# A change to a kernel

A Trainium2 kernel in raw Bass. Each change is traced through the code before it is run; then its result is given, and at the end why.

## The inputs

From the reference program:

~~~python
D_MODEL = 1024
BATCH = 1
SEQ = 256
DEPTH = 2
N_A = DEPTH // 2
N_B = DEPTH - N_A
CONV_W = 3
N_HEADS = 8
HEAD_DIM = D_MODEL // N_HEADS
BLOCK = 256
TOPK = 3
Q_CHUNK = 32
ROT_DIM = HEAD_DIM // 4
ROPE_THETA = 500000.0
MEM_LEN = 256
MEM_HEADS = 4
MEM_HEAD_DIM = D_MODEL // MEM_HEADS
D_FF = ((8 * D_MODEL + 3 * 256 - 1) // (3 * 256)) * 256
EPS = 1e-6
DEPTH_2 = 1
DN_HEADS = 8
DN_HEAD_DIM = 128
DN_WIDTH = DN_HEADS * DN_HEAD_DIM
CONV_K = 5
CHUNK = 64
MLA_HEADS = 8
Q_LORA = 512
KV_LORA = 256
NOPE_DIM = 128
ROPE_DIM = 64
V_DIM = 128
QK_DIM = NOPE_DIM + ROPE_DIM
MLA_WIDTH = MLA_HEADS * V_DIM
ROPE_THETA_2 = 10000.0
Q_BLOCK = 128
N_EXPERTS = 16
CAPACITY_FACTOR = 2
D_EXPERT = 1024
N_BRANCHES = 2
N_MOD = 6
IN_SPLITS = (3 * DN_WIDTH,
             DN_WIDTH,
             2 * DN_HEADS,
             2 * DN_HEADS,
             Q_LORA,
             KV_LORA,
             ROPE_DIM,
             N_BRANCHES * D_MODEL)
N_IN = sum(IN_SPLITS)
def setup_inputs(seed=0):
    out = dict(first_inputs(seed))
    for name, value in second_inputs(seed + 1).items():
        if name != "x":
            out[name + "_2"] = value
    return out
def setup_inputs(seed=0):
    import zlib
    import numpy as np
    out = dict(_drawn_inputs(seed))
    spreads = {}
    factors = {'norm_mem': 8.0,
     'norm_memkv': 8.0,
     'norm_ffn': 3.278,
     'norm_final': 2.714,
     'kv_norm': 8.0,
     'b_mod_2': 4.165,
     'g_mix_2': 5.612,
     'a_log_2': 2.745,
     'dn_o_gain_2': 8.0,
     'q_gain_2': 8.0,
     'w_uq_2': 3.131,
     'kv_gain_2': 8.0,
     'g_ffn_2': 5.005}
    for name, (base, spread) in spreads.items():
        noise = np.random.default_rng([zlib.crc32(name.encode()), seed]).standard_normal(out[name].shape)
        drawn = base * np.exp(spread * noise) if base else spread * noise
        out[name] = __import__('jax').numpy.asarray(drawn.astype(out[name].dtype))
    for name, factor in factors.items():
        out[name] = (out[name] * factor).astype(out[name].dtype)
    return out
~~~

## The kernel

This version passes the check below. Parts that the changes do not touch are left out, as marked.

~~~python
import math
import concourse.bass as bass
import numpy as np
from concourse import mybir
ALU = mybir.AluOpType
ACT = mybir.ActivationFunctionType
F32 = mybir.dt.float32
F32R = mybir.dt.float32r
I32 = mybir.dt.int32
AX_X = mybir.AxisListType.X
P = 128
EPS = 1e-6
RING = 4
LANDED = 2 * 16
AHEAD = 2
CHUNK_W = 2048
BANK = 512
SEQ = 256
D = 1024
KT = D // P
# ... lines 21 to 42 left out
    def do(self, fn, *after):
        self.n += 1
        def run(e):
            for sem, value in after:
                e.wait_ge(sem, value)
            fn(e).then_inc(self.sem, 1)
        self.ops.append(run)
        return (self.sem, self.n)
    def raw(self, fn):
        self.ops.append(fn)
class Chain:
    def __init__(self, e, sem, base):
        self.e, self.sem, self.base, self.k = e, sem, base, 0
    def link(self, ins):
        self.k += 1
        ins.then_inc(self.sem, 1)
        self.e.wait_ge(self.sem, self.base + self.k)
# ... lines 60 to 64 left out
def build(nc, A, out):
    sbuf_at = {}
    top = [0]
    def place(name, shape, dt, offset=None):
        size = 4 * int(np.prod(shape[1:]))
        if offset is None:
            offset = top[0]
            top[0] += (size + 31) // 32 * 32
        sbuf_at[name] = offset
        return nc.alloc_sbuf_tensor_at(name, list(shape), dt, offset=BASE + offset)
    BASE = (nc.sbuf_base + 63) // 64 * 64
    S = {n: nc.alloc_semaphore(n) for n in (
        "pe_done", "act_done", "dve_done", "pool_done", "sp_done",
        "pe_chain", "act_chain", "dve_chain", "pool_chain",
        "hi_ready", "lo_ready", "chunk_used", "act_evac", "dve_evac")}
# ... lines 80 to 86 left out
    G = [sums_at[:, b * BANK:(b + 1) * BANK] for b in range(4)]
    X = [nc.alloc_psum_tensor(f"bank{b}", [P, BANK], F32) for b in range(4)]
    raw = [place(f"w_raw{s}", [P, CHUNK_W], F32) for s in range(RING)]
    whi = [place(f"w_hi{s}", [P, CHUNK_W], F32R) for s in range(RING)]
    wlo = [place(f"w_lo{s}", [P, CHUNK_W], F32R, offset=sbuf_at[f"w_raw{s}"]) for s in range(RING)]
# ... lines 92 to 98 left out
    swap1 = place("swap1", [ROT, ROT], F32)
    rope1 = place("rope1", [ROT, 2, SEQ], F32)
    rope2 = place("rope2", [P, 2, SEQ], F32)
    x = place("x", [P, TT, D], F32)
    h_hi = place("h_hi", [P, KT, SEQ], F32R)
    h_lo = place("h_lo", [P, KT, SEQ], F32R)
# ... lines 105 to 110 stand in the diff
        n = 0
        evac_a = 4
        evac_v = 4
        tiles = None
        bank = 0
    st = Stream()
    def all_used():
        return (S["chunk_used"], RING + st.n)
# ... lines 119 to 123 left out
    def finish(rows_done, rows):
        stored = nc.alloc_semaphore("stored")
        waits = [all_used(), dve_evacs(), act_evacs(), (S["pool_done"], pool.n)]
# ... lines 127 to 152 left out
    def halves(parts):
        if len(parts) == 2:
            return parts
        (dst, src), = parts
# ... lines 157 to 161 left out
    def load_chunks(n, source, base, beside=None):
        def run(e):
            def one(c, u):
# ... lines 165 to 169 left out
                if beside and c in beside:
                    beside[c](e)
            if beside:
# ... lines 173 to 184 left out
    def lo_split(e, m, slot):
# ... lines 186 to 188 left out
        e.tensor_tensor(wlo[slot][:, 0:w], raw[slot][:, 0:w], whi[slot][:, 0:w].bitcast(F32),
                        ALU.subtract).then_inc(S["lo_ready"], 1)
# ... lines 191 to 204 left out
    def first_lo_half(j):
        hs = slice(j * CHUNK_W // 2, (j + 1) * CHUNK_W // 2)
        def run(e):
            e.wait_ge(S["hi_ready"] if j else first_halves_hi, 1)
            ins = e.tensor_tensor(wlo[0][:, hs], raw[0][:, hs], whi[0][:, hs].bitcast(F32), ALU.subtract)
# ... lines 210 to 212 left out
    def gemm(n, source, pe_chunk, act_chunk=None, dve_chunk=None, ready=(), act_ready=(),
             dve_ready=(), follow=AHEAD, act_links=0, dve_links=0, banks_of=None, width=CHUNK_W,
# ... lines 215 to 224 left out
        free = [list(bank_free[(b0 + c) % RING]) for c in range(RING)]
        for c in range(max(0, n - RING), n):
            bank_free[(b0 + c) % RING] = [(evac, e0 + c + 1)]
        def run_pe(e):
            for sem, value in ready:
# ... lines 230 to 252 left out
        def runner(split, chunk, waits, sem, evbase, links, chain):
            def run(e, only=None):
                def one(c, u):
                    splits(e, c, u, split)
                    if chunk is not None:
# ... lines 258 to 261 left out
                        ch = Chain(e, chain[0], chain[1] + c * links)
                        chunk(e, c, (u + b0) % RING, ch).then_inc(sem, 1)
# ... lines 264 to 289 left out
    def chunk_in_parts(source, parts, bk=None, act_chunk=None, dve_chunk=None, act_ready=(), dve_ready=(), dve_links=0, by_dve=False, split_at=0, beside=None, apart=False, late_split=False):
# ... lines 291 to 297 left out
        free = list(bank_free[bk])
# ... lines 299 to 310 left out
        def run_last(e):
            parts[-1](e, bk, slot).then_inc(S["chunk_used"], 1)
# ... lines 313 to 319 left out
        def run_dve(e):
# ... lines 321 to 323 left out
            dve_chunk(e, 0, bk, Chain(e, S["dve_chain"], links)).then_inc(S["dve_evac"], 1)
# ... lines 325 to 347 left out
    def cols(W, width=256, first=0):
        K = W.shape[0]
        v = W.rearrange("(k p) n -> p k n", p=P)
        k = K // P
        def source(c, slot):
            return [(slot[:, 0:k * width].rearrange("p (k n) -> p k n", k=k),
                     v[:, :, bass.ds(c * width + first, width)])]
        return source
    def fm_chunk(bh, bl, width=256, kts=KT):
        fs = width // P
        def chunk(e, c, u, slot):
            by_tile = st.tiles is not None
            for f, k in ([(f, k) for k in range(kts) for f in range(fs)] if by_tile else
# ... lines 361 to 365 left out
                end = k == kts - 1 and (f == fs - 1 or not by_tile)
# ... lines 367 to 372 left out
    def tm_chunk(bh, bl, width=256, kts=KT):
        def chunk(e, c, u, slot):
            for t in range(TT):
                dst = G[u][:, t * width:(t + 1) * width]
                for k in range(kts):
                    if t == 0:
                        wait_tile(e, k)
                    xs = slice(t * P, (t + 1) * P)
                    w0, w1 = whi[slot][:, k * width:(k + 1) * width], wlo[slot][:, k * width:(k + 1) * width]
                    e.matmul(dst, bh[:, k, xs], w0, start=(k == 0), stop=False)
                    e.matmul(dst, bh[:, k, xs], w1, start=False, stop=False)
                    ins = e.matmul(dst, bl[:, k, xs], w0, start=False, stop=(k == kts - 1))
            return ins
        return chunk
# ... lines 387 to 418 left out
    def copy_fm(dst):
        flat = dst.rearrange("p k t -> p (k t)")
        return lambda e, c, u, ch: e.activation(flat[:, bass.ds(c * BANK, BANK)], G[u][:, :], ACT.Copy)
    def copy_tm(dst, width=256, first=0):
        return lambda e, c, u, ch: e.activation(
            dst[:, :, bass.ds(first + c * width, width)],
            G[u][:, 0:TT * width].rearrange("p (t n) -> p t n", t=TT), ACT.Copy)
    def add_tm(dst, width=256):
        def chunk(e, c, u, ch):
            d = dst[:, :, bass.ds(c * width, width)]
            return e.tensor_tensor(d, d, G[u][:, :].rearrange("p (t n) -> p t n", t=TT), ALU.add)
        return chunk
# ... lines 431 to 437 left out
    V1 = r
    vrow = place("vrow", [P, 3, P], F32, offset=F0 + 32832)
    def col(name, k=0):
        return vcol[:, vat[name] + k:vat[name] + k + 1]
    misc = nc.alloc_semaphore("vectors_in")
# ... lines 443 to 450 stand in the diff
        e.dma_start(x[:, :, :], A["x"][0].rearrange("(t p) d -> p t d", p=P)).then_inc(x_in, 16)
    sp.raw(load_x)
    act.raw(lambda e: e.dma_start(vrow[0:16, 0, :], A["norm_mix"].rearrange("a (k p) -> (a k) p", p=P)).then_inc(mix_in, 16))
    def load_vectors(e):
        for n_, k_ in VROWS[1:]:
# ... lines 456 to 492 left out
    def rstd_rows(src, ready, width, half=None, by_act=False):
# ... lines 494 to 496 left out
        a_ = dve.do(lambda e: e.tensor_tensor_reduce(
            out=xn[:, 0, 0:width], in0=src[:, 0, :], in1=src[:, 0, :], scale=1.0, scalar=0.0,
            op0=ALU.mult, op1=ALU.add, accum_out=ss[:, 0:1]), *ready)
        b_ = act.do(lambda e: e.activation(xn[:, 1, 0:width], src[:, 1, :], ACT.Square,
                                           accum_out=ss[:, 1:2]), *(half or ready))
# ... lines 502 to 512 left out
    def norm_rows(src, ready, half=None, by_act=False):
        rs, t = rstd_rows(src, ready, D, half, by_act)
        t0 = dve.do(lambda e: e.tensor_scalar(xn[:, 0, :], src[:, 0, :], rs[:, 0:1], None, ALU.mult), t)
        t1 = act.do(lambda e: e.activation(xn[:, 1, :], src[:, 1, :], ACT.Copy, scale=rs[:, 1:2]), t)
        return [t0, t1]
    def turn_rows(src, ready, by_pair=None):
        toks = []
        for j in range(KT // 2):
            w = list(ready) + (by_pair[j] if by_pair else []) + [t_id] + ([xfree[j]] if xfree[j] else [])
# ... lines 522 to 530 left out
    def split_features(toks, gain, free, into=None, behind=None, behind_pair=None):
        tls = []
        to_hi, to_lo = into or (h_hi, h_lo)
        for j in range(KT // 2):
            tp = toks[j]
            pair = [(2 * j + kk, X[j][:, kk * SEQ:(kk + 1) * SEQ]) for kk in range(2)]
            for k, xj in pair:
                th = act.do(lambda e, k=k, xj=xj: e.activation(to_hi[:, k, :], xj, ACT.Copy, scale=gain(k)),
                            tp, *free, *([behind[k]] if behind else []))
            for k, xj in pair:
                tl = dve.do(lambda e, k=k, xj=xj: e.scalar_tensor_tensor(
                    out=to_lo[:, k, :], in0=xj, scalar=gain(k), in1=to_hi[:, k, :].bitcast(F32),
                    op0=ALU.mult, op1=ALU.subtract), th)
            xfree[j] = tl
            tls += [tl, tl]
# ... lines 546 to 549 left out
    def split_biased(toks, gain, bias, free, whole):
# ... lines 551 to 555 left out
        def by_act(j):
            for k in (2 * j, 2 * j + 1):
                whole_at[j] = xfree[j] = act.do(lambda e, k=k: e.activation(
                    whole[:, j, k % 2, :], X[j][:, k % 2 * SEQ:(k % 2 + 1) * SEQ], ACT.Identity, bias=bias(k), scale=gain(k)), toks[j])
# ... lines 560 to 569 left out
        for j in range(KT // 2):
            tl = dve.do(lambda e, j=j: e.tensor_tensor(
                h_lo[:, 2 * j:2 * j + 2, :], whole[:, j, :, :], h_hi[:, 2 * j:2 * j + 2, :].bitcast(F32), ALU.subtract), hi_at[j])
            tls += [tl, tl]
        tiles_of[tls[-1]] = tls
        return tls[-1]
    def norm_to_features(src, ready, gain, free, vector=None):
        rows = norm_rows(src, ready)
        if vector is not None:
# ... lines 579 to 585 stand in the diff
        first_q = [0] * 2 if causal is None else [m * P for m in range(2)]
        def scores(h):
            b = h % 2
            w = list(ready(h) if callable(ready) else ready) + ([xfree[b]] if xfree[b] else []) + ([t_soft[h - 2]] if h >= 2 else [])
            tok = None
            for t_ in range(TT):
                tok = pe.do(lambda e, h=h, t_=t_, b=b: score(e, h, t_, X[b][:, t_ * SEQ:t_ * SEQ + keys_of[t_]]), *w)
                w = []
            return tok
        def softmax(h, ts):
# ... lines 596 to 599 left out
            p3 = pbuf[b]
            wfree = [t_pt[h - 2]] if h >= 2 else []
            if causal is not None:
                src = p3[:, :, :]
                tms = [dve.do(lambda e, t_=t_, n=keys_of[t_]: e.tensor_tensor(
                    p3[:, t_, 0:n], s3[:, t_, 0:n], causal[:, t_, 0:n], ALU.add), ts, *wfree, *ready) for t_ in range(TT)]
# ... lines 606 to 611 left out
            t = dve.do(lambda e: e.tensor_scalar(nb, mx, -scale, None, ALU.mult), t)
            for t_ in range(TT):
                te = act.do(lambda e, t_=t_, n=keys_of[t_]: e.activation(
                    p3[:, t_, 0:n], src[:, t_, 0:n], ACT.Exp, bias=nb[:, t_:t_ + 1], scale=scale,
# ... lines 616 to 622 left out
        def turn(h, tp):
            b = h % 2
            w = [tp] + ([xfree[2]] if xfree[2] else []) + [t_id]
            for m in range(2):
                for t_ in range(first_q[m] // P, TT):
                    tok = pe.do(lambda e, m=m, t_=t_, b=b: e.transpose(
                        X[2][:, m * SEQ + t_ * P:m * SEQ + (t_ + 1) * P],
                        pbuf[b][:, t_, m * P:(m + 1) * P], ident[:, :]), *w)
                    w = []
            t_pt[h] = tok
            w = [t_pv[h - 1]] if h >= 1 else []
            if causal is None:
                tc = act.do(lambda e: e.activation(ptbuf[:, :, :], X[2][:, :].rearrange("p (m q) -> p m q", m=2),
                                                   ACT.Copy), tok, *w)
            else:
                flat = ptbuf[:, :, :].rearrange("p m q -> p (m q)")
                for m in range(2):
                    cs = slice(m * SEQ + first_q[m], (m + 1) * SEQ)
                    tc = act.do(lambda e, cs=cs: e.activation(flat[:, cs], X[2][:, cs], ACT.Copy), tok, *w)
            xfree[2] = tc
            return tc
        def values(h, tc):
            in_G = second is not None and h % 2 == 0
            to = G[second] if in_G else X[3]
            w = [tc, *bank_free[second]] if in_G else [tc] + ([xfree[3]] if xfree[3] else [])
            for d in range(kts):
                for m in range(2):
                    f0 = (h * kts + d) * P
                    tok = pe.do(lambda e, d=d, m=m, f0=f0, q=first_q[m]: e.matmul(
                        to[:, d * SEQ + q:(d + 1) * SEQ], v[:, m, f0:f0 + P], ptbuf[:, m, q:SEQ],
                        start=(m == 0), stop=(m == 1)), *w)
# ... lines 654 to 662 stand in the diff
            else:
                xfree[3] = tl
            return tl
        tls = []
        def by_parts():
            tp = {h: softmax(h, scores(h)) for h in range(2)}
            next(parts, None)
            for h in range(heads):
                tc = turn(h, tp[h])
                if h + 2 < heads:
                    tp[h + 2] = softmax(h + 2, scores(h + 2))
                next(parts, None)
                if h == heads - 1:
                    modulate_folded(vector)
                tl = values(h, tc)
                tls.extend([tl] * kts)
            return tl
        def by_heads():
            ts = scores(0)
            tp = softmax(0, ts)
            for h in range(heads):
                if h + 1 < heads:
                    ts = scores(h + 1)
                if h == 0 and "first" in beside:
                    beside["first"]()
                if h in ahead:
                    ahead[h]()
                tc = turn(h, tp)
                if h + 1 < heads:
                    tp = softmax(h + 1, ts)
                if h in beside:
                    beside[h]()
                tl = values(h, tc)
                tls.extend([tl] * kts)
                if h in behind:
                    behind[h]()
            return tl
        tl = by_parts() if parts else by_heads()
        tiles_of[tl] = tls
        xfree[0] = xfree[1] = t_soft[heads - 1]
        return tl
    xn_rope = place("xn_rope", [P, KT, SEQ], F32, offset=sbuf_at["xn"])
# ... lines 705 to 708 left out
    pb0 = place("pb0", [P, TT, SEQ], F32, offset=F0 + 32832)
    pb1 = place("pb1", [P, TT, SEQ], F32, offset=F0 + 34880)
    ptb = place("ptb", [P, 2, SEQ], F32, offset=F0 + 38976)
# ... lines 712 to 716 left out
    causal = place("causal", [P, TT, SEQ], F32, offset=F0 + 36928)
# ... lines 718 to 731 left out
    t_z0 = pool.do(lambda e: e.memset(zT[:, :, 0:CONV1 - 1], 0.0))
# ... lines 733 to 743 left out
        free = list(bank_free[3]) + [t_cw] if j == 0 else []
# ... lines 745 to 778 left out
        free = list(bank_free[3])
# ... lines 780 to 792 left out
    t = pool.do(lambda e: e.memset(causal[:, :, :], 0.0))
    for t_ in range(TT):
        t = pool.do(lambda e, t_=t_: e.affine_select(
            out=causal[:, t_, :], in_=causal[:, t_, :], compare_op=ALU.is_ge, fill=-1e30,
# ... lines 797 to 810 left out
    first_lo_half(0)
    turned = turn_rows(xn, rows)
    unread_identity(3)
    th = split_features(turned, lambda k: col("norm_mix", k), [t_gain], behind_pair={0: lambda: first_lo_half(1)})
    first_split(1)
    t = t_swap
# ... lines 817 to 822 stand in the diff
            t = pool.do(lambda e: e.tensor_scalar(ang[:, 1, :], ang[:, 2, :], -ROUND, None, ALU.add), t)
            for part, (a_, b_) in zip((TP1, TP2, TP3), ((0, 2), (2, 3), (3, 2))):
                t = pool.do(lambda e, p_=part, b_=b_: e.tensor_scalar(ang[:, b_, :], ang[:, 1, :], -p_, None, ALU.mult), t)
                t = pool.do(lambda e, a_=a_, b_=b_: e.tensor_tensor(ang[:, b_, :], ang[:, b_, :], ang[:, a_, :], ALU.add), t)
            t = pool.do(lambda e, s_=shift: e.tensor_scalar(ang[:, 3, :], ang[:, 2, :], s_ * TWO_PI, 3.1415925, ALU.add, ALU.min), t)
            t = pool.do(lambda e, j=j, q=q: e.tensor_scalar(angles[:, 2 * j + q, :], ang[:, 3, :], -3.1415925, None, ALU.max), t)
    t_ang = t
    W = A["conv_w_in"][0]
    def copy_bc(first):
        return lambda e, c, u, ch: e.activation(bc_flat[:, (first + c) * BANK:(first + c + 1) * BANK], G[u][:, :], ACT.Copy)
    gemm(4, cols(W), fm_chunk(h_hi, h_lo), act_chunk=copy_bc(0), ready=[th])
# ... lines 834 to 841 left out
    t_vcol = xfree[0] = dve.do(lambda e: e.tensor_copy(vcol[:, 128:248], V0[:, 128:248]))
    t = act.do(lambda e: e.activation(csil[:, :], vcol[:, vat["c_2"]:vat["c_2"] + KT], ACT.Silu), t_vcol)
    t_cw = dve.do(lambda e: e.tensor_copy(cw[:, :, 32:33], csil[:, :].rearrange("p (k a) -> p k a", a=1)), t, t_cw0)
    mem_rows = norm_rows(mem, [(mem_in, 16), th], by_act=True)
    gemm(4, cols(W, first=D), fm_chunk(h_hi, h_lo), act_chunk=copy_bc(4))
    t_bc = act_evacs()
    def conv_chunk(e, c, u, ch):
        k0 = 2 * c
        z2 = zT[:, k0:k0 + 2, CONV1 - 1:PADZ]
        ch.link(e.tensor_tensor(z2, G[u][:, :].rearrange("p (k t) -> p k t", k=2), cT[:, k0:k0 + 2, :], ALU.mult))
        for w in range(CONV1):
            for k in (k0, k0 + 1):
                y = cT[:, k, :]
                wc = vcol[:, vat["conv_w"] + w * KT + k:vat["conv_w"] + w * KT + k + 1]
                if w == 0:
                    ins = e.tensor_scalar(y, zT[:, k, 0:SEQ], wc, None, ALU.mult)
                else:
                    ins = e.scalar_tensor_tensor(out=y, in0=zT[:, k, w:w + SEQ], scalar=wc, in1=y,
                                                 op0=ALU.mult, op1=ALU.add)
# ... lines 861 to 875 stand in the diff
         beside={j: mod_load(1, j) for j in range(4)})
# ... lines 877 to 883 stand in the diff
        x_ready = dve_evacs()
        rows = norm_rows(x, [x_ready])
        if l == 0:
            gemm(2, cols(W, first=D), tm_chunk(*features), act_chunk=copy_tm(vv), act_ready=[x_ready])
        else:
            gemm(1, cols(W, first=D + 512), tm_chunk(*features), act_chunk=copy_tm(vv, first=512), act_ready=[x_ready],
                 beside={0: mod_load(4, 0)})
        tx = split_features(turn_rows(xn, rows), lambda k: col("norm_mem", 8 * l + k), [all_used()], into=into)
        if l == 0:
            gemm(2, cols(W, first=D + 512), tm_chunk(*features), act_chunk=copy_tm(vv, first=512))
        else:
            gemm(1, cols(W, first=D + 768), tm_chunk(*features), act_chunk=copy_tm(vv, first=768), beside={0: mod_load(4, 1)})
        gemm(3, cols(A["mem_w_q"][l]), fm_chunk(*into), act_chunk=copy_fm(qT), ready=[tx], act_ready=[tx],
             beside={j: mod_load(4, 2 + j) for j in range(2)} if l else None,
# ... lines 898 to 900 left out
        last_queries = chunk_in_parts(cols(A["mem_w_q"][l], first=768), [fm_part(*into, f) for f in range(2)], late_split=True,
                                      act_chunk=lambda e, c, u, ch: e.activation(
                                          qT[:, 6:8, :], G[u][:, :].rearrange("p (k t) -> p k t", k=2), ACT.Copy))
        def score(e, h, t_, dst):
            for k in (2 * h, 2 * h + 1):
                ins = e.matmul(dst, qT[:, k, t_ * P:(t_ + 1) * P], key(k), start=(k == 2 * h), stop=(k == 2 * h + 1))
            return ins
        value_bank = next(b for b in ((st.bank + 3) % RING, (st.bank + 2) % RING) if b != 3)
# ... lines 909 to 915 stand in the diff
        tx = norm_to_features(x, [dve_evacs()], lambda k: col("norm_ffn", 8 * l + k), [all_used()], vector=(2, 5)[l])
        W = A["ffn_w_gu"][l].rearrange("(k p) (h n) -> p k h n", p=P, h=2)
        def source(c, slot):
            dst = slot[:, :].rearrange("p (k h n) -> p k h n", k=KT, h=2)
            return [(dst[:, :, h, :], W[:, :, h, bass.ds(c * P, P)]) for h in range(2)]
        ta = act_evacs()
        def act_silu(e, c, u, ch):
# ... lines 923 to 925 left out
        def dve_gate(e, c, u, ch):
            e.wait_ge(S["act_evac"], ea0 + c + 1)
            pr = prod_g[:, u % 2, :]
            ch.link(e.tensor_tensor(pr, silu_g[:, u % 2, :], G[u][:, SEQ:2 * SEQ], ALU.mult))
            ch.link(e.tensor_copy(a_hi[:, bass.ds(c, 1), :], pr.rearrange("p (a t) -> p a t", a=1)))
            return e.tensor_tensor(a_lo[:, bass.ds(c, 1), :], pr.rearrange("p (a t) -> p a t", a=1),
                                   a_hi[:, bass.ds(c, 1), :].bitcast(F32), ALU.subtract)
        gemm(FT, source, fm_chunk(h_hi, h_lo), act_chunk=act_silu, dve_chunk=dve_gate, dve_links=2,
             ready=[tx], act_ready=[tx], dve_ready=[tx], beside={5: load_late} if l else None)
# ... lines 935 to 940 left out
        for b in DOWN_BANKS:
            t_, hf = b // 2, b % 2
            xs = x[:, t_, hf * BANK:(hf + 1) * BANK]
            tok = dve.do(lambda e, b=b, xs=xs: e.tensor_tensor(xs, xs, G[b][:, :], ALU.add), done[b])
            bank_free[b] = [tok]
            if after_bank:
                after_bank(t_, hf, xs, tok)
            if b == 3:
                half = [tok]
        return tok, half, extra
# ... lines 951 to 953 left out
    def down(n, source, beside, held):
        n0 = down_n["n"]
        down_n["n"] += 4
        free = [list(w) for w in bank_free]
        all_gated = dve_evacs()
        def chunk(e, c, u, slot):
# ... lines 960 to 962 left out
            for kb in ([(kk, b) for b in DOWN_BANKS for kk in range(2)] if last else
# ... lines 964 to 969 left out
                for t_ in (b // 2,):
                    for hf in (b % 2,):
# ... lines 972 to 974 left out
                        xh, xl = a_hi[:, k, t_ * P:(t_ + 1) * P], a_lo[:, k, t_ * P:(t_ + 1) * P]
# ... lines 976 to 981 left out
        gemm_straight(n, source, chunk, beside, held)
        done = {b: (down_bank, 3 * (n0 // 4) + i + 1) for i, b in enumerate(DOWN_BANKS[:3])}
        done[DOWN_BANKS[3]] = all_used()
        return done
    def gemm_straight(n, source, chunk, beside, held=0):
        base = st.n
        load_chunks(n, source, base, beside)
# ... lines 989 to 994 left out
        def ahead(split, n):
# ... lines 996 to 998 left out
        act.raw(ahead(hi_split, n))
        dve.raw(ahead(lo_split, n - held))
        st.n += n
    def rope_fm(buf, tiles, tab, swap, rows, ready, tmp, first=0, between=None):
# ... lines 1003 to 1005 left out
        for j in range(n):
            kk = min(2, tiles - 2 * j)
            b = (first + j) % 4
            w = list(ready) + ([xfree[b]] if xfree[b] else [])
# ... lines 1010 to 1012 left out
            td = dve.do(lambda e, b=b, cs=cs, kk=kk: e.tensor_tensor(
                tf[:, cs].rearrange("p (k t) -> p k t", k=kk),
                X[b][0:rows, 0:kk * SEQ].rearrange("p (k t) -> p k t", k=kk),
                tab[:, 1:2, :].broadcast_to((rows, kk, SEQ)), ALU.mult), tp, t_rope, *ready)
# ... lines 1017 to 1022 left out
    mem_attention(0, h2, (h_hi, h_lo), lambda k: kT[:, k, :], 1)
# ... lines 1024 to 1028 left out
    th = split_features(turned, lambda k: col("kv_norm", k), [all_used()])
    th2 = split_features(turned, lambda k: col("norm_mix", 8 + k), [all_used()], into=h2,
                         behind=tiles_of[th])
    gemm(4, cols(A["w_kv"]), fm_chunk(h_hi, h_lo), act_chunk=copy_fm(kT), ready=[th], act_ready=[th2])
    t_k = act_evacs()
    v_first = chunk_in_parts(cols(A["w_kv"], first=D), [tm_part(h_hi, h_lo, t_) for t_ in range(TT)],
                             act_chunk=lambda e, c, u, ch: copy_tm(vv)(e, 0, u, ch))
# ... lines 1036 to 1040 left out
    gemm(3, cols(A["w_kv"], first=D + 256), tm_chunk(h_hi, h_lo), act_chunk=copy_tm(vv, first=256))
    t_memkv = split_features(turn_rows(xn, rows), lambda k: col("norm_memkv", 8 + k), [all_used()])
    gemm(4, cols(A["moba_w_q"][0]), fm_chunk(*h2), act_chunk=copy_fm(qT), ready=[th2], act_ready=[t_memkv],
         beside={j: mod_load(0, j) for j in range(4)}, folds={c: [(0, c - 1)] for c in (1, 2, 3)})
    t_q = act_evacs()
    def keys2_part(c, bk=None, late_split=False):
        return chunk_in_parts(cols(A["mem_w_kv"][1], first=c * 256), [fm_part(h_hi, h_lo, f) for f in range(2)], bk=bk,
                              late_split=late_split,
                              act_chunk=lambda e, c_, u, ch: e.activation(
                                  keys2[c // 3][:, 2 * c % 6:2 * c % 6 + 2, :], G[u][:, :].rearrange("p (k t) -> p k t", k=2), ACT.Copy))
    def values2_part(c, bk=None):
        return chunk_in_parts(cols(A["mem_w_kv"][1], first=D + c * 256), [tm_part(h_hi, h_lo, t_) for t_ in range(TT)], bk=bk,
                              act_chunk=lambda e, c_, u, ch: copy_tm(vv, first=c * 256)(e, 0, u, ch))
# ... lines 1054 to 1062 left out
        yield from keys2_part(2, bk=1, late_split=True)
        yield from keys2_part(3, bk=2)
        yield from values2_part(0, bk=0)
        yield from values2_part(1, bk=1)
    memory_side = memory_parts()
    def score1(e, h, t_, dst):
# ... lines 1069 to 1075 stand in the diff
    mem_done = [all_used(), dve_evacs(), act_evacs()]
    gt = place("gt", [P, 2, D], F32, offset=F0)
    brow = place("brow", [P, MW], F32, offset=F0 + 24576)
    gate_rows = nc.dram_tensor("gate_rows", [2, D], F32, kind="Internal").ap()
    gfin = place("gfin", [P, D], F32, offset=F0 + 36928)
    mcol = place("mcol", [P, 4, KT], F32, offset=KEEP)
# ... lines 1082 to 1136 left out
    def gained(t_, hf, xs, tok):
        hs = slice(hf * BANK, (hf + 1) * BANK)
        b = 2 * t_ + hf
        bank_free[b] = [act.do(lambda e: e.activation(G[b][:, :], xs, ACT.Square, scale=D ** -0.5, accum_out=sum_at(0, t_, hf)), tok)]
        t_y[t_, hf] = dve.do(lambda e: e.tensor_tensor(xn[:, t_, hs], xs, gfin[:, hs], ALU.mult), tok, (gfin_in, 48))
        if b != DOWN_BANKS[-1]:
            t_sums.append(act.do(lambda e: e.activation(nrow[:, t_, hs], xn[:, t_, hs], ACT.Square, scale=D ** -0.5, accum_out=sum_at(1, t_, hf)),
                                 t_y[t_, hf]))
        else:
            early = dve.do(lambda e: e.scalar_tensor_tensor(
                out=vq[:, 2:4], in0=sums[:, 0:4:2], scalar=EPS, in1=sums[:, 4:8:2], op0=ALU.mult, op1=ALU.add), *t_sums)
            t_sums.append(dve.do(lambda e: e.tensor_tensor_reduce(
                out=nrow[:, t_, hs], in0=xn[:, t_, hs], in1=xn[:, t_, hs], scale=1.0 / D, scalar=0.0,
# ... lines 1150 to 1176 left out
    th = split_biased(turned, lambda k: mcol[:, 1, k:k + 1], lambda k: mcol[:, 0, k:k + 1], [tcol, all_used()], ht4)
# ... lines 1178 to 1184 left out
    vm = place("vm", [P, TT, D], F32, offset=F0 + 24576)
# ... lines 1186 to 1237 left out
    class Conv:
# ... lines 1239 to 1255 left out
        def chunk(self, c, in_parts=False):
# ... lines 1257 to 1287 left out
            if in_parts:
                parts = [fm_part(h_hi, h_lo, f) for f in range(2)]
                if in_parts == "apart" and c < 5:
                    parts[1:] = [fm_part(h_hi, h_lo, 1, ks) for ks in (range(0, 4), range(4, 8))]
                return chunk_in_parts(self.source(c), parts, act_chunk=act_pad,
                                      dve_chunk=dve_conv, dve_links=9, dve_ready=[self.tz], apart=in_parts == "apart")
# ... lines 1294 to 1301 left out
        return chunk_in_parts(cols(Win, first=C_Z + c * 256), [tm_part(h_hi, h_lo, t_, ks_) for t_ in range(TT) for ks_ in np.array_split(range(KT), pieces // 2)],
                              act_chunk=lambda e, c_, u, ch: e.activation(
                                  zs[:, :, c * 256:(c + 1) * 256], G[u][:, :].rearrange("p (t n) -> p t n", t=TT),
                                  ACT.Copy if c < 2 else ACT.Silu),
                              act_ready=[mod_done], bk=bk)
# ... lines 1307 to 1316 left out
    gemm(3, cols(Win, first=C_CQ), fm_chunk(h_hi, h_lo), act_chunk=lat_evac, ready=[th], act_ready=[th, t_x0])
# ... lines 1318 to 1331 left out
    gemm(1, kr_source, kr_chunk, act_chunk=kr_evac, width=KT * 96)
    t_krab = act_evacs()
    sums_done = {}
    for j, (k0, k1) in enumerate(((0, 4), (4, 6))):
# ... lines 1336 to 1348 left out
    for j, (k0, k1) in enumerate(((0, 4), (4, 6))):
# ... lines 1350 to 1412 left out
    gemm(4, uq_source, uq_chunk, act_chunk=uq_evac, ready=[t_lq], act_ready=[t_l], width=4 * 384,
         beside={c: uq_rotated(c) for c in range(4)})
# ... lines 1415 to 1444 left out
    t_kz = pool.do(lambda e: e.memset(krz[0][64:128, :], 0.0), t_l)
    t_kz = pool.do(lambda e: e.memset(krz[1][0:64, :], 0.0), t_kz)
# ... lines 1447 to 1451 left out
        dve.do(lambda e, b=b, cs=cs: e.tensor_tensor(krz[b][cs, :], krr[cs, :], krt[cs, :], ALU.add), t, t_l)
    t_q = rope_fm(qr, 4, rope2, swap2, P, [t_uq, t_swap2], xn_rope)
    t_rope2 = t_q
# ... lines 1455 to 1459 left out
    t_ukv = act_evacs()
# ... lines 1461 to 1473 left out
        pool.do(lambda e, b=b, cs=cs: e.memset(blk[cs, cs], 1.0), t)
        pool.do(lambda e, b=b, cs=cs: e.memset(hal[cs, b, :], 1.0), t)
        t2 = pool.do(lambda e, b=b, cs=cs: e.memset(tri[cs, :, cs], 1.0), t)
        pool.do(lambda e, cs=cs: e.affine_select(out=id64[cs, :], in_=id64[cs, :], compare_op=ALU.not_equal,
                                                 fill=1.0, base=0, pattern=[[-1, CH]], channel_multiplier=1), t2)
        pool.do(lambda e, cs=cs: e.affine_select(out=tri[cs, 0, cs], in_=tri[cs, 0, cs], compare_op=ALU.is_ge,
                                                 fill=0.0, base=0, pattern=[[1, CH]], channel_multiplier=-1), t2)
        pool.do(lambda e, cs=cs: e.affine_select(out=tri[cs, 1, cs], in_=tri[cs, 1, cs], compare_op=ALU.is_ge,
                                                 fill=0.0, base=0, pattern=[[-1, CH]], channel_multiplier=1), t2)
# ... lines 1483 to 1565 left out
    class Group:
# ... lines 1567 to 1687 left out
        def inverse(self, bk, bfree, turn_bank, hooks, scaled_free, *free):
# ... lines 1689 to 1700 left out
            def small_mm(out_bank, lhs, rhs, *w):
                for s_ in range(NS):
                    for b in range(2):
                        cs = slice(64 * b, 64 * b + 64)
                        tok = pe.do(lambda e, cs=cs, s_=s_: e.matmul(out_bank[cs, s_ * 64:s_ * 64 + 64], lhs[cs, s_, :],
# ... lines 1706 to 1731 left out
            def scaled_keys(turned, t_):
                from_, store, b, tp = turned[t_]
                for d_ in range(2):
                    for h in range(4):
                        s_ = d_ * 8 + self.h0 + h
                        tok = act.do(lambda e, d_=d_, h=h, s_=s_: e.activation(
# ... lines 1738 to 1741 left out
            def scaled_keys_dve(turned, t_):
                from_, store, b, tp = turned[t_]
                for d_ in range(2):
                    gv = streams(ek, self.h0)[:, t_, d_, :].rearrange("p (h a) -> p h a", a=1).broadcast_to((P, 4, P))
                    tok = dve.do(lambda e, d_=d_, gv=gv: e.tensor_tensor(
# ... lines 1747 to 1750 left out
            def scaled_values(turned, t_):
                from_, store, b, tp = turned[t_]
                for c in (2 * t_, 2 * t_ + 1):
                    cs = slice(64 * (c % 2), 64 * (c % 2) + 64)
                    for d_ in range(2):
                        step = 3 - c if d_ else c
                        gv = streams(beta, self.h0)[cs, t_, d_, :].rearrange("p (h a) -> p h a", a=1).broadcast_to((64, 4, P))
                        tok = dve.do(lambda e, cs=cs, step=step, gv=gv: e.tensor_tensor(
# ... lines 1759 to 1884 left out
    def sig_tm(dst, func, first=0):
        return lambda e, c, u, ch: e.activation(
            dst[:, :, first + c * 256:first + (c + 1) * 256], G[u][:, :].rearrange("p (t n) -> p t n", t=TT), func)
    first_gat = chunk_in_parts(cols(Win, first=C_G + D), [tm_part(h_hi, h_lo, t_) for t_ in range(TT)],
# ... lines 1889 to 1894 left out
    unit_side = group[0].unit(lambda: [(st.bank + j) % RING for j in range(4)], t_rope2, split_squares=True)
# ... lines 1896 to 1912 left out
            next(unit_side)
            next(unit_side)
            next(gates_side)
            next(gates_side)
        elif h == 7:
            next(unit_side)
# ... lines 1919 to 1925 stand in the diff
    gat_ready.append(to)
    conv[0].last_silu()
    def gate_chunk(dst, col0, func, c, *free):
        gemm(1, cols(Win, first=col0 + c * 256), tm_chunk(h_hi, h_lo), act_chunk=sig_tm(dst, func, c * 256), act_ready=list(free))
    def weave(*parts):
        parts = [iter(p_) for p_ in parts]
        while parts:
            for p_ in list(parts):
                if next(p_, parts) is parts:
                    parts.remove(p_)
    def mla_out(c):
        def chunk(e, c_, u, ch):
            cs = slice(c * 256, (c + 1) * 256)
            return e.tensor_tensor(merged[:, :, cs], G[u][:, :].rearrange("p (t n) -> p t n", t=TT), gat[:, :, cs], ALU.mult)
        gemm(1, cols(A["w_o_mla_2"][0], first=c * 256), tm_chunk(a_hi, a_lo), dve_chunk=chunk,
             ready=[to] if c == 0 else [], dve_ready=[t_gat, to])
    def first_masks():
        yield from group[0].decays(X, xl, to)
        group[0].exponents(to)
        yield
        yield from group[0].masks(X, xl, to)
    xl = {b: [xfree[b]] for b in range(4)}
    first_side = first_masks()
    conv[1] = Conv(1, to, conv[0].silu[5])
    for c in range(4):
        if c:
            gate_chunk(gat, C_G + D, ACT.Sigmoid, c, to)
# ... lines 1953 to 1971 left out
    t_mla = [all_used(), dve_evacs(), act_evacs()]
# ... lines 1973 to 1991 left out
    t_multiplied = [all_used()]
# ... lines 1993 to 1999 left out
        free = [group[0].t_T, group[0].t_vb, *group[0].t_ks]
# ... lines 2001 to 2023 left out
        return chunk_in_parts(cols(Win, first=C_G + c * 256), [tm_pairs(h_hi, h_lo, pairs[a_:b_]) for a_, b_ in ((0, 5), (5, 10), (10, 16))],
                              split_at=1 if c < 3 else None, act_chunk=lambda e, c_, u, ch: sig_tm(ga, ACT.Sigmoid, c * 256)(e, 0, u, ch), act_ready=group[0].done)
# ... lines 2026 to 2046 left out
    class OutNorm:
# ... lines 2048 to 2086 left out
        def features(self, j, bk, *free):
# ... lines 2088 to 2092 left out
            k0 = self.h0 + 2 * j
# ... lines 2094 to 2097 left out
            th = act.do(lambda e: e.activation(hi, x3, ACT.Copy, scale=gain), tp)
            tl = dve.do(lambda e: e.scalar_tensor_tensor(out=lo, in0=x3, scalar=gain, in1=hi.bitcast(F32),
# ... lines 2100 to 2180 left out
    def merged_features(c, t_in):
# ... lines 2182 to 2184 left out
        th = act.do(lambda e: e.activation(h_hi[:, dsl, :], x3, ACT.Copy), tp)
        tl = dve.do(lambda e: e.tensor_tensor(h_lo[:, dsl, :], x3, h_hi[:, dsl, :].bitcast(F32), ALU.subtract), th)
# ... lines 2187 to 2210 left out
    for c in range(1, 4):
        half = chunk_in_parts(cols(A["w_o_dn_2"][0], first=c * 256),
                              [lambda e, u, slot, c=c, t=t: dn_chunk(c, (t,))(e, 0, u, slot) for t in range(TT)],
                              dve_chunk=merge(c), dve_links=1, by_dve=True, split_at=0 if c < 3 else None)
# ... lines 2215 to 2345 left out
    def residual_in(*chunks):
        for c in chunks:
            tok = pe.do(lambda e, c=c: e.matmul(G[c][:, :].rearrange("p (t n) -> p t n", t=TT), ident[:, :],
                                                x[:, :, c * 256:(c + 1) * 256], start=True, stop=False), t_x1)
        return tok
    def router_part(c):
        for t_ in range(TT):
            for k in (2 * c, 2 * c + 1):
                tok = pe.do(lambda e, t_=t_, k=k: e.matmul(
# ... lines 2355 to 2370 left out
    first_out = chunk_in_parts(cols(A["w_out_2"][0]), [out_part(range(0, 4)), out_part(range(4, 6)), out_part(range(6, 8))],
                               dve_chunk=residual(0), dve_links=1, by_dve=True, split_at=None, beside=next_experts(0))
# ... lines 2373 to 2505 left out
        dve.do(lambda e, c=c: e.tensor_copy(gtq[32 * c:32 * c + 32, :], gt[32 * c:32 * c + 32, 1, c * 256:(c + 1) * 256]), tp)
# ... lines 2507 to 2679 left out
    arrays, A = {}, {}
# ... lines 2681 to 2683 left out
        A[name] = nc.dram_tensor(f"in_{name}_dram", a.shape, mybir.dt.from_np(a.dtype), kind="ExternalInput").ap()
# ... lines 2685 to 2688 left out
~~~

## The check

Each version is built for the chip and then run in the instruction-level simulator with its race detector on. The run must end, and the outputs must be finite and agree with the reference within bounds. A version can fail by a data race, a semaphore race, a deadlock, NaN or inf, wrong values, a read of memory that it has not written, or a refusal by the build. The simulator fills memory that was never written with NaN and refuses most reads of bytes that still belong to an earlier tile.

## Change 1, to the kernel above

~~~diff
--- before.py
+++ after.py
@@ -105,6 +105,9 @@
     xn = place("xn", [P, TT, D], F32)
     a_hi = place("a_hi", [P, FT, SEQ], F32R)
     a_lo = place("a_lo", [P, FT, SEQ], F32R)
+    o_hi = place("o_hi", [P, KT, SEQ], F32R, offset=sbuf_at["a_hi"] + 128)
+    o_lo = place("o_lo", [P, KT, SEQ], F32R, offset=sbuf_at["a_lo"] - 128)
+    m_hi = place("m_hi", [P, KT, SEQ], F32R, offset=sbuf_at["a_hi"] + 8 * SEQ * 4 + 256)
     invf = place("invf", [P, 2], F32)
     F0 = top[0]
     class Stream:
@@ -443,8 +446,8 @@
     mix_in = nc.alloc_semaphore("first_gain_in")
     x_in = nc.alloc_semaphore("x_in")
     pos_in = nc.alloc_semaphore("positions_in")
-    ang = place("ang", [P, 4, SEQ], F32, offset=sbuf_at["a_hi"] + 16384)
-    pos_f = place("pos_f", [P, 2, SEQ], F32, offset=sbuf_at["a_hi"] + 20480)
+    ang = place("ang", [P, 4, SEQ], F32, offset=sbuf_at["a_hi"] + 16640)
+    pos_f = place("pos_f", [P, 2, SEQ], F32, offset=sbuf_at["a_hi"] + 20736)
     angles = place("angles", [P, 4, SEQ], F32, offset=sbuf_at["a_lo"] + 16384)
     pos_i = place("pos_i", [P, 2, SEQ], I32, offset=sbuf_at["a_lo"] + 20480)
     def load_x(e):
@@ -579,7 +582,8 @@
             for j in range(4):
                 modulate(vector, j)
         return split_features(turn_rows(xn, rows), gain, free)
-    def attention(heads, kts, scale, score, v, pbuf, ptbuf, ready, vector=None, causal=None, free=(), parts=None, second=None, beside=None, behind=None, ahead=None):
+    def attention(heads, kts, scale, score, v, pbuf, ptbuf, ready, vector=None, causal=None, free=(), parts=None, second=None, beside=None, behind=None, ahead=None, out=(o_hi, o_lo)):
+        out_hi, out_lo = out
         t_soft, t_pt, t_pv = {}, {}, {}
         sc0 = 64
         keys_of = [SEQ] * TT if causal is None else [(t_ + 1) * P for t_ in range(TT)]
@@ -654,9 +658,9 @@
                     w = []
             t_pv[h] = tok
             o3 = to[:, 0:kts * SEQ].rearrange("p (d q) -> p d q", d=kts)
-            th = act.do(lambda e: e.activation(a_hi[:, h * kts:(h + 1) * kts, :], o3, ACT.Copy), tok, *free)
-            tl = dve.do(lambda e: e.tensor_tensor(a_lo[:, h * kts:(h + 1) * kts, :], o3,
-                                                  a_hi[:, h * kts:(h + 1) * kts, :].bitcast(F32),
+            th = act.do(lambda e: e.activation(out_hi[:, h * kts:(h + 1) * kts, :], o3, ACT.Copy), tok, *free)
+            tl = dve.do(lambda e: e.tensor_tensor(out_lo[:, h * kts:(h + 1) * kts, :], o3,
+                                                  out_hi[:, h * kts:(h + 1) * kts, :].bitcast(F32),
                                                   ALU.subtract), th, *free)
             if in_G:
                 bank_free[second] = [tl]
@@ -817,6 +821,7 @@
     for j in range(2):
         tp_ = pool.do(lambda e, j=j: e.tensor_copy(pos_f[:, j, :], pos_i[:, j, :]), (pos_in, 48))
         t = pool.do(lambda e, j=j: e.tensor_scalar(ang[:, 0, :], pos_f[:, j, :], invf[:, j:j + 1], None, ALU.mult), tp_, t)
+        t_pos_read = t
         for q, shift in ((0, 0.25), (1, 0.0)):
             t = pool.do(lambda e, s_=shift: e.tensor_scalar(ang[:, 1, :], ang[:, 0, :], 1.0 / TWO_PI, s_, ALU.mult, ALU.add), t)
             t = pool.do(lambda e: e.tensor_scalar(ang[:, 2, :], ang[:, 1, :], ROUND, None, ALU.add), t)
@@ -861,15 +866,15 @@
                 ch.link_but_one(ins, last=(w, k) == (CONV1 - 1, k0 + 1))
         y2 = cT[:, k0:k0 + 2, :]
         ch.link(e.tensor_tensor(y2, y2, bT[:, k0:k0 + 2, :], ALU.mult))
-        ch.link(e.tensor_copy(a_hi[:, k0:k0 + 2, :], y2))
-        return e.tensor_tensor(a_lo[:, k0:k0 + 2, :], y2, a_hi[:, k0:k0 + 2, :].bitcast(F32), ALU.subtract)
-    h2 = (a_hi[:, 8:16, :], a_lo[:, 8:16, :])
+        ch.link(e.tensor_copy(o_hi[:, k0:k0 + 2, :], y2))
+        return e.tensor_tensor(o_lo[:, k0:k0 + 2, :], y2, o_hi[:, k0:k0 + 2, :].bitcast(F32), ALU.subtract)
+    h2 = (m_hi, a_lo[:, 8:16, :])
     keys2 = [place("keys2a", [P, 6, SEQ], F32, offset=sbuf_at["a_lo"] + 16 * SEQ * 4),
-             place("keys2b", [P, 2, SEQ], F32, offset=sbuf_at["a_hi"] + 16 * SEQ * 4)]
+             place("keys2b", [P, 2, SEQ], F32, offset=sbuf_at["m_hi"] + 8 * SEQ * 4)]
     t_memkv = split_features(turn_rows(xn, mem_rows), lambda k: col("norm_memkv", k), [t_vcol], into=h2)
     ev0 = st.evac_v
     gemm(4, cols(W, first=2 * D), fm_chunk(h_hi, h_lo), dve_chunk=conv_chunk, dve_links=9,
-         dve_ready=[t_bc, t_z0, t_vcol])
+         dve_ready=[t_bc, t_z0, t_vcol, t_pos_read])
     t_conv_out = dve_evacs()
     tiles_of[t_conv_out] = [(S["dve_evac"], ev0 + k // 2 + 1) for k in range(KT)]
     gemm(4, cols(A["mem_w_kv"][0]), fm_chunk(*h2), act_chunk=copy_fm(kT), ready=[t_memkv], act_ready=[t_conv_out],
@@ -877,7 +882,7 @@
     for j, (tab, n_) in enumerate(((rope1, ROT), (rope2, P))):
         for q in range(2):
             t_rope = act.do(lambda e, j=j, q=q, tab=tab, n_=n_: e.activation(tab[:, q, :], angles[0:n_, 2 * j + q, :], ACT.Sin), t_ang)
-    gemm(4, cols(A["conv_w_out"][0]), tm_chunk(a_hi, a_lo), dve_chunk=add_tm(x), ready=[t_conv_out],
+    gemm(4, cols(A["conv_w_out"][0]), tm_chunk(o_hi, o_lo), dve_chunk=add_tm(x), ready=[t_conv_out],
          folds={c: [(1, c)] for c in range(4)})
     def mem_attention(l, features, into, key, vector):
         W = A["mem_w_kv"][l]
@@ -909,7 +914,7 @@
         to = attention(4, 2, 256 ** -0.5, score, vv, (pb0, pb1), ptb,
                        lambda h: [values_ready, (S["act_evac"], q_evacs - 2 + h)], free=[all_used()],
                        vector=vector, parts=last_queries, second=value_bank)
-        gemm(4, cols(A["mem_w_o"][l]), tm_chunk(a_hi, a_lo), dve_chunk=add_tm(x), ready=[to])
+        gemm(4, cols(A["mem_w_o"][l]), tm_chunk(o_hi, o_lo), dve_chunk=add_tm(x), ready=[to])
         for j in range(4):
             sp.raw(mod_load((2, 5)[l], j))
     def ffn(l, between=None, after_bank=None):
@@ -1069,7 +1074,7 @@
         return e.matmul(dst, qT[:, h, t_ * P:(t_ + 1) * P], kT[:, h, 0:(t_ + 1) * P], start=True, stop=True)
     to = attention(8, 1, 128 ** -0.5, score1, vv, (pb0, pb1), ptb, [t_q, t1, t_causal],
                    causal=causal, free=[all_used()], vector=0, parts=memory_side, second=3)
-    gemm(4, cols(A["moba_w_o"][0]), tm_chunk(a_hi, a_lo), dve_chunk=add_tm(x), ready=[to])
+    gemm(4, cols(A["moba_w_o"][0]), tm_chunk(o_hi, o_lo), dve_chunk=add_tm(x), ready=[to])
     mem_attention(1, (h_hi, h_lo), h2, lambda k: keys2[k // 6][:, k % 6, :], 4)
     A0 = sbuf_at["a_hi"]
     XN = sbuf_at["xn"]
@@ -1919,7 +1924,7 @@
     def score2(e, h, t_, dst):
         e.matmul(dst, qn[:, h, t_ * P:(t_ + 1) * P], kn[:, h, :], start=True, stop=False)
         return e.matmul(dst, qr[:, h // 2, t_ * P:(t_ + 1) * P], krz[h % 2][:, :], start=False, stop=True)
-    to = attention(8, 1, 192 ** -0.5, score2, vm, (pb0, pb1), ptb, [t_ukv, t_rope2, t_kz], free=[all_used()],
+    to = attention(8, 1, 192 ** -0.5, score2, vm, (pb0, pb1), ptb, [t_ukv, t_rope2, t_kz], free=[all_used()], out=(a_hi, a_lo),
                    beside={"first": z_second, **{h: lambda h=h: beside_head(h) for h in range(1, 8)}},
                    behind={h: lambda h=h: behind_head(h) for h in (2, 4, 7)},
                    ahead={h: lambda h=h: ahead_of_head(h) for h in (2, 4)})
~~~

### Trace

1. The hunks, in order.
- New names over existing bytes: `o_hi` at a_hi+128, `o_lo` at a_lo-128, `m_hi` at a_hi+8448. `top[0]` does not move for them.
- `ang` moves to a_hi+16640 and `pos_f` to a_hi+20736; `angles` and `pos_i` stay.
- `attention` gets `out=(o_hi, o_lo)`, and its two evacuations write `out_hi` and `out_lo`.
- The pool angle loop records `t_pos_read`.
- `conv_chunk` writes `o_hi` and `o_lo`; `h2` becomes `(m_hi, a_lo[:, 8:16, :])`; `keys2b` moves behind `m_hi`; the conv gemm's `dve_ready` gains `t_pos_read`.
- Three output gemms (`conv_w_out`, `mem_w_o`, `moba_w_o`) read `o_hi` and `o_lo`.
- The second block's attention passes `out=(a_hi, a_lo)`.

2. Bytes. `D_FF` = (8959 // 768) * 256 = 2816, so FT = 22 and `a_hi` has 22 * 1024 = 22528 bytes per partition. This is a multiple of 32, so `a_lo` starts at a_hi+22528. With a_hi at 0: `o_hi` 128..8320, `m_hi` 8448..16640, `keys2b` 16640..18688, `ang` 16640..20736, `pos_f` 20736..22784, `o_lo` 22400..30592. The a_lo half of `h2` is 30720..38912; `angles` is 38912..43008, `pos_i` 43008..45056, and `keys2a` 38912..45056. The last byte of `a_lo` is 45055. All stays inside the pair.

3. New overlaps: `pos_f` now crosses into `a_lo` by 256 bytes and shares 22400..22784, or 384 bytes, with `o_lo`. Can the conv's write of `o_lo` chunk 0 reach these bytes before the pool has read `pos_f[:, 1, :]`? The pool reads it only in `ang[:, 0, :], pos_f[:, j, :]`. On trip j=0 `t_pos_read` is the token of that multiply for row 0. On trip j=1 it is overwritten with the token for row 1, and it keeps this value after the loop. The multiply waits for `tp_`, the copy that writes the row, and for the previous `t`. A wait on the last token therefore covers both writes and both reads.

4. Does that wait stand before the write? `dve_ready=[t_bc, t_z0, t_vcol, t_pos_read]` belongs to the gemm whose `dve_chunk` is `conv_chunk`. Its handling is in left-out lines of `gemm`, but the same list carries `t_bc` and `t_z0`, which chunk 0's multiplies need. The `o_lo` write is the last instruction of the chunk, behind the chain of links. Later chunks run on the same DVE stream. Chunk 0 covers k 0 and 1, bytes 22400..24448, and it alone touches the shared 384 bytes. Closed.

5. Can the new wait close a cycle? The vector engine now waits for the pool. The recorded multiply waits for `(pos_in, 48)`, the pool chain and `t_swap`, all issued earlier in the program. None of the printed pool operations on that chain wait for the conv's DVE work. No cycle appears.

6. Is `ang` clear of the memory features? `t_memkv = split_features(..., into=h2)` writes `m_hi` 8448..16640 while the pool may still be using `ang`. `m_hi` ends exactly where `ang` begins. The low half at 30720 is clear of `pos_f` (ends 22784) and of `angles` (starts 38912). Leaving `ang` at 16384 would have overlapped by 256 bytes; the move removes that.

7. Conv output: chunk c writes k0 = 2c. For c=0 `o_hi` gets 128..2176; for c=2, 4224..6272; for c=3, 6272..8320. `m_hi` starts at 8448, and `o_lo` ends at 30592 below 30720. `conv_w_out` reads `o_hi` and `o_lo` with `ready=[t_conv_out]`. The lookup `tiles_of[t_conv_out]` still counts one DVE evacuation per chunk, so writer and reader agree in name and order.

8. Memory attention 0: 4 heads of kts=2 write tiles 0..7 of an 8-tile tensor; h=3 writes 6:8. `free=[all_used()]` is after the conv output gemm, whose reads of `o_hi` are thus done. The high part is read back by DVE under `out_hi` after `th`. Then `mem_w_o` reads the same names under `ready=[to]`.

9. FFN 0: `dve_gate` writes `a_hi` tile 0 (0..1024), overlapping `o_hi`, and at c=21 tile 21 (21504..22528), overlapping `o_lo`. Could `mem_w_o` still be reading? `dve_ready=[tx]`, and `tx` comes from a split with `[all_used()]` taken after that gemm. Those reads have finished.

10. Moba phase: `th2` writes `h2` after `all_used()`, past the FFN down reads. `moba_w_q` reads `m_hi`. Attention heads 0..7 write `o_hi` tile h under `free=[all_used()]`, in bytes apart from `m_hi`, `keys2b` and `keys2a`. The memory parts filling `keys2b` at 16640..18688 meet no live printed buffer there: the FFN down reads of `a_hi` are past, and `ang` is dead since `t_rope`, which consumed `angles` before the FFN overwrote it.

11. Memory attention 1: `into=h2` writes `m_hi` up to 16640, just short of `keys2b`, which scores read as keys 6 and 7. The late query parts read `h2`, and the heads write `o_hi` up to 8320 and `o_lo` up to 30592. Both are disjoint from `h2`.

12. Second block: `out=(a_hi, a_lo)` and `mla_out` reads `tm_chunk(a_hi, a_lo)`. Names agree, and buffers from `A0` keep their addresses. Inside `attention` the parameter `out` hides the kernel's outputs, but printed lines use only `out_hi` and `out_lo`.

13. Legality: each shift is a whole number of 4-byte elements. The Trainium skill's SBUF page asks that an operand start at a multiple of its element size, which holds. `m_hi` is a tensor instead of a slice, used like `h_hi` in `fm_chunk` and `split_features`. The placement of `mem` and some conv buffers is left out, so a hidden alias at a_lo+0..256 cannot be ruled out; nothing printed shows one.

14. Weighing: every printed reader and writer was renamed together. The riskiest access is chunk 0's `o_lo` write over `pos_f`, closed by `t_pos_read` in `dve_ready`. The forecast is a pass, with leftover doubt for unseen placements.

Verdict before the run: it passes the check (chance of passing: 84 in 100).

### Result

The version passed the check.

## Why change 1 passed

A near version failed with a data race:

~~~text
RaceCondition: Single-core race (core 0)
WRITE(m_hi_82) without proper synchronization with prior op READ(ang_85) which is Pool instruction #63, but this WRITE is only synchronized with Pool instructions through #21.
Prior Instruction I-17900 :  PL TensorTensor wait:S[pool_done]>=57 out=[dt.float32@ang_85_set+512:[[1024, 128], [1, 256]]] in=[dt.float32@ang_85_set+512:[[1024, 128], [1, 256]], dt.float32@ang_85_set:[[1024, 128], [1, 256]]] op=AluOpType.add  update:S[pool_done]++1
[cut]
~~~

From that version to this one:

~~~diff
--- before.py
+++ after.py
@@ -447,6 +447,6 @@
     x_in = nc.alloc_semaphore("x_in")
     pos_in = nc.alloc_semaphore("positions_in")
-    ang = place("ang", [P, 4, SEQ], F32, offset=sbuf_at["a_hi"] + 16384)
-    pos_f = place("pos_f", [P, 2, SEQ], F32, offset=sbuf_at["a_hi"] + 20480)
+    ang = place("ang", [P, 4, SEQ], F32, offset=sbuf_at["a_hi"] + 16640)
+    pos_f = place("pos_f", [P, 2, SEQ], F32, offset=sbuf_at["a_hi"] + 20736)
     angles = place("angles", [P, 4, SEQ], F32, offset=sbuf_at["a_lo"] + 16384)
     pos_i = place("pos_i", [P, 2, SEQ], I32, offset=sbuf_at["a_lo"] + 20480)
@@ -822,4 +822,5 @@
         tp_ = pool.do(lambda e, j=j: e.tensor_copy(pos_f[:, j, :], pos_i[:, j, :]), (pos_in, 48))
         t = pool.do(lambda e, j=j: e.tensor_scalar(ang[:, 0, :], pos_f[:, j, :], invf[:, j:j + 1], None, ALU.mult), tp_, t)
+        t_pos_read = t
         for q, shift in ((0, 0.25), (1, 0.0)):
             t = pool.do(lambda e, s_=shift: e.tensor_scalar(ang[:, 1, :], ang[:, 0, :], 1.0 / TWO_PI, s_, ALU.mult, ALU.add), t)
@@ -874,5 +875,5 @@
     ev0 = st.evac_v
     gemm(4, cols(W, first=2 * D), fm_chunk(h_hi, h_lo), dve_chunk=conv_chunk, dve_links=9,
-         dve_ready=[t_bc, t_z0, t_vcol])
+         dve_ready=[t_bc, t_z0, t_vcol, t_pos_read])
     t_conv_out = dve_evacs()
     tiles_of[t_conv_out] = [(S["dve_evac"], ev0 + k // 2 + 1) for k in range(KT)]
~~~

With `a_hi` at 0, `m_hi` covers bytes 8448..16640. The near version put `ang` at 16384, so the first 256 bytes of its row 0 lay inside `m_hi`. The `th` copy in `split_features(..., into=h2)`, whose listed ready token is `t_vcol`, does not wait for the pool's angle loop. The message names that pair: a write of `m_hi_82` ordered with Pool only through #21, against a read of `ang` row 0 by Pool #63.

Moving `ang` to 16640 makes the two ranges meet without sharing a byte, so no wait is needed there.

The move also pushes `pos_f` to 20736..22784, across `o_lo`, which starts at 22400. They share 384 bytes, all in `pos_f` row 1. After the loop `t_pos_read` is the token of the multiply that reads row 1, and `dve_ready=[t_bc, t_z0, t_vcol, t_pos_read]` puts it ahead of the conv's writes. In the near version `pos_f` ended at 22528 and shared 128 bytes with `o_lo` without that token. Its message does not name this pair; whether it would be reported alone is not run.

The deciding rule comes from the code and the message: different engines touching the same SBUF bytes, at least one of them writing, need a semaphore order, or disjoint bytes.

On a chip. No chip run of this version is shown, and a pass in the simulator leaves that open.

The trace in hindsight. The outcome and its grounds were right. Step 6 decided it: it found the 256-byte overlap of `m_hi` with the old `ang` position, which is the pair in the near version's message. Steps 3 and 4 closed the overlap that the move enlarged, and 384 recounts correctly. 

Step 4 rested on the left-out part of `gemm` that consumes `dve_ready`, step 5 on the unprinted definition of `t_swap`, and step 13 on unprinted placements. The pass settles these doubts for the simulator: no race was reported for a hidden alias, and the new DVE wait on Pool did not deadlock.

To carry over. When a buffer is shifted over shared bytes, recompute the range of every alias beside it, including scratch used by another engine. For each overlap that remains, find the last access's token, or a later one that covers it, in the new writer's waits, directly or through a chain like `tx` in step 9.
